# A change to a kernel

A Trainium2 kernel in raw Bass. Each change is traced through the code before it is run; then its result is given, and at the end why.

## The inputs

From the reference program:

~~~python
D_MODEL = 1024
BATCH = 1
SEQ = 512
DEPTH = 2
CONF_WIDTH = 512
CONF_KERNEL = 31
SC_WIDTH = 512
SC_KERNEL = 3
MLA_HEADS = 8
QK_NOPE = 64
QK_ROPE = 32
V_HEAD = 64
Q_LORA = 384
KV_LORA = 256
MLA_WIDTH = MLA_HEADS * V_HEAD
ROPE_THETA = 10000.0
Q_BLOCK = 128
N_BRANCH = 3
LN_EPS = 1e-5
RMS_EPS = 1e-6
DEEPNORM_ALPHA = (2 * DEPTH) ** 0.25
DEEPNORM_BETA = (8 * DEPTH) ** -0.25
ADA_SCALE = 0.5
IN_SIZES = (2 * CONF_WIDTH, CONF_WIDTH, 3 * SC_WIDTH, SC_WIDTH, Q_LORA, KV_LORA, QK_ROPE, MLA_WIDTH, N_BRANCH * D_MODEL)
D_IN = 2 * CONF_WIDTH + CONF_WIDTH + 3 * SC_WIDTH + SC_WIDTH + Q_LORA + KV_LORA + QK_ROPE + MLA_WIDTH + N_BRANCH * D_MODEL
CTX_LEN = 256
GRID_W = 64
N_MIXERS = 2
EXPAND = 2
D_INNER = EXPAND * D_MODEL
MLSTM_HEADS = 4
MLSTM_HEAD_DIM = D_INNER // MLSTM_HEADS
CHUNK = 64
CONV_K = 3
FOURIER_GROUPS = 8
FOURIER_GROUP_DIM = D_INNER // FOURIER_GROUPS
N_MLSTM_LAYERS = (DEPTH + 1) // 2
N_FOURIER_LAYERS = DEPTH // 2
EPS = 1e-6
H = MLSTM_HEADS
def setup_inputs(seed=0):
    out = dict(first_inputs(seed))
    for name, value in second_inputs(seed + 1).items():
        if name != "x":
            out[name + "_2"] = value
    return out
def setup_inputs(seed=0):
    import zlib
    import numpy as np
    out = dict(_drawn_inputs(seed))
    spreads = {}
    factors = {'b_ada': 8.0,
     'conv_a_w': 2.808,
     'conv_a_b': 8.0,
     'ln_a_g': 8.0,
     'ln_a_b': 8.0,
     'q_norm_g': 8.0,
     'kv_norm_g': 8.0,
     'w_uq': 8.0,
     'w_ukv': 4.372,
     'w_c_out': 4.558,
     'm_conv_b_2': 3.446,
     'm_b_i_2': 8.0}
    for name, (base, spread) in spreads.items():
        noise = np.random.default_rng([zlib.crc32(name.encode()), seed]).standard_normal(out[name].shape)
        drawn = base * np.exp(spread * noise) if base else spread * noise
        out[name] = __import__('jax').numpy.asarray(drawn.astype(out[name].dtype))
    for name, factor in factors.items():
        out[name] = (out[name] * factor).astype(out[name].dtype)
    return out
~~~

## The kernel

This version passes the check below. Parts that the changes do not touch are left out, as marked.

~~~python
from contextlib import ExitStack
import numpy as np
import concourse.bass as bass
from concourse import mybir
F32 = mybir.dt.float32
F32R = mybir.dt.float32r
I32 = mybir.dt.int32
ACT = mybir.ActivationFunctionType
ALU = mybir.AluOpType
AX = mybir.AxisListType.X
D = 1024
KT = D // 128
S = 512
# ... lines 14 to 22 left out
SM_SCALE = (NOPE + ROPE) ** -0.5
# ... lines 24 to 31 left out
FG = 8
FD = E2 // FG
# ... lines 34 to 37 left out
RING = 3
Q_BANK = (4, 5, 0, 1)
KV_BANK = (3, 6)
U_TMP = (0, 1, 3)
ADA_PARTS = 3 * D // S
# ... lines 43 to 51 left out
FIRST_VEC = _at = 3 * KT
# ... lines 53 to 65 left out
NVEC = _at
# ... lines 67 to 80 left out
def program(nc, io, known):
    ctx = ExitStack()
    with ctx:
# ... lines 84 to 91 left out
        R_H, R_U, R_W = 0, 16 * KB, 48 * KB
        R_ADA, R_L, R_B = 84 * KB, 92 * KB, 122 * KB
        R_T, R_Q, R_V, R_C = 138 * KB, 148 * KB, 180 * KB, 196 * KB
        T = 2 * KB
        x = at(R_H, [128, KT, S])
        uH, uL = at(R_U, [128, KT, S], F32R), at(R_U + 16 * KB, [128, KT, S], F32R)
        w_raw = [at(R_W + 4 * KB * i, [128, BLK]) for i in range(RING)]
        w_hi = [at(R_W + 4 * KB * (RING + i), [128, BLK], F32R) for i in range(RING)]
        w_lo = [at(R_W + 4 * KB * (2 * RING + i), [128, BLK], F32R) for i in range(RING)]
        ADA_RING = 8
        ada_raw = [at(o, [128, S]) for o in (R_ADA, R_ADA + T, R_T + 3 * T, R_T + 4 * T, *(R_Q + (6 + i) * T for i in range(2)),
                                             *(R_Q + (14 + i) * T for i in range(2)))]
        W_ADA = 256
        SHIFT, SCALE = 0, 1
# ... lines 106 to 112 stand in the diff
        def raw_of(b): return own_raw[b] if b in own_raw else w_raw[b % RING]
        def hi_of(b): return own_hi[b] if b in own_hi else w_hi[b % RING]
        def lo_of(b): return own_lo[b] if b in own_lo else w_lo[b % RING]
        q_lat, kv_lat = at(R_L, [128, 3, S]), at(R_L + 3 * T, [128, 2, S])
        qnH, qnL = at(R_L + 5 * T, [128, 3, S], F32R), at(R_L + 8 * T, [128, 3, S], F32R)
        knH, knL = at(R_L + 11 * T, [128, 2, S], F32R), at(R_L + 13 * T, [128, 2, S], F32R)
        PA = TAPS_A - 1
# ... lines 120 to 124 left out
        tmp = [at(R_T + T * i, [128, S]) for i in range(5)]
# ... lines 126 to 136 left out
        vec = at(R_C + 2 * T, [128, NVEC])
# ... lines 138 to 142 left out
        ada = at(o_small + 384, [128, 5, 3 * KT])
        o_small += 384 + 480 + 32
        eps_ln, eps_rms = at(o_small, [128, 1]), at(o_small + 32, [128, 1])
        scale1 = at(o_small + 64, [128, 2, KT])
# ... lines 147 to 156 left out
        banks = [ctx.enter_context(nc.psum_tensor(f"bank{i}", [128, 512], F32)) for i in range(8)]
        x_park = nc.dram_tensor("x_park", [KT, 128, S], F32, kind="Internal").ap()
        pe_done, act_done, dve_done = sem("pe_done"), sem("act_done"), sem("dve_done")
        weights_hi, weights_lo = sem("weights_hi"), sem("weights_lo")
        raw_landed = [sem(f"raw_landed{i}") for i in range(RING)]
        ada_landed = [sem(f"ada_landed{i}") for i in range(ADA_RING)]
        shift_landed, scale_landed = ([[sem(f"{n}_landed{g}{half}") for half in range(2)] for g in range(4)] for n in ("shift", "scale"))
        own_landed, first_vec_landed = sem("own_landed"), sem("first_vec_landed")
        ada_sums, ada_taken = sem("ada_sums"), sem("ada_taken")
        c_landed, vec_landed, consts_landed, pos_landed = (sem(f"{n}_landed") for n in ("c", "vec", "consts", "pos"))
        x_landed = [sem(f"x_landed{i}") for i in range(KT)]
# ... lines 168 to 260 left out
        P, A, Dn = cp.when, ca.when, cd.when
        def V(name, l=0, j=0, n=1):
            return vec[:, VEC[name, l] + j:VEC[name, l] + j + n]
# ... lines 264 to 289 left out
        ADA_DONE = [[max(m for m, t in enumerate(tiles) if t == k) for k in range(len(order))] for tiles, order in zip(ADA_TILE, ADA_ORDER)]
# ... lines 291 to 293 left out
        @block.sync
        def _(sp):
            def first_block(b):
                sp.dma_start(raw_of(b)[:], io["blocks"][b]).then_inc(own_landed if b in own_raw else raw_landed[b % RING], 16)
            def first_shift(g, half):
                tiles = io["w_ada"][8 * (g // 2) + 4 * half:8 * (g // 2) + 4 * half + 4].rearrange("t p c -> p t c")
# ... lines 300 to 316 stand in the diff
                sp.wait_ge(weights_lo, b + 1)
                sp.dma_start(w_raw[slot][:], io["blocks"][b + RING]).then_inc(raw_landed[slot], 16)
            def load_product(l, k):
                n = ADA_BEFORE[l] + k
                sp.dma_start(ada_raw[n % ADA_RING][:], io["w_ada"][ADA_ORDER[l][k]]).then_inc(ada_landed[n % ADA_RING], 16)
            def load_products(l, at):
                if at == ADA_FIRST:
                    sp.wait_ge(pe_done, P(l, "s", len(UNITS) - 1))
# ... lines 325 to 327 left out
                for k in range(len(ADA_ORDER[l]) - ADA_RING):
                    if at == ADA_AT[l][ADA_DONE[l][k]] + 1:
                        sp.wait_ge(ada_sums, len(ADA_PRODUCTS[0]) * l + ADA_DONE[l][k] + 1)
                        load_product(l, k + ADA_RING)
            for l in range(L1):
# ... lines 333 to 336 left out
                with sp.Fori(first // RING if l else 2, (first + ADA_FIRST) // RING) as i:
# ... lines 338 to 342 left out
            for n, source in enumerate(A_SOURCE):
                b = BASE_A - RING + n
                sp.wait_ge(weights_lo, b + 1)
                sp.dma_start(w_raw[b % RING][:], io["blocks"][source]).then_inc(raw_landed[b % RING], 16)
            with sp.Fori(BASE_B // RING - 1, NBLOCKS // RING - 1) as i:
# ... lines 348 to 350 left out
        def _(pool):
# ... lines 352 to 365 left out
            for b in range(B_UKV(0)):
                pool.wait_ge(weights_hi, b + 1)
                for i in range(0, BLK, POOL_PIECE):
                    part = slice(i, i + POOL_PIECE)
                    low = pool.tensor_tensor(lo_of(b)[:, part], raw_of(b)[:, part], hi_of(b)[:, part].bitcast(F32), ALU.subtract)
# ... lines 371 to 397 left out
        def _(act):
            split = [0]
            def split_to(n):
                while split[0] < min(n, NBLOCKS):
                    b = split[0]
                    if b in own_raw:
                        act.wait_ge(own_landed, 16)
                    elif b % RING == 0 and b:
                        act.wait_ge(raw_landed[0], 16 * (b // RING))
                    else:
                        act.wait_ge(raw_landed[b % RING], 16 * (b // RING + 1))
                    if b - RING == AB["gates", 0]:
                        act.wait_ge(dve_done, Dn("gate_w", 0))
                    elif b >= 2 * RING:
                        act.wait_ge(pe_done, P("block", b - (2 * RING if b < 3 * RING else RING)))
                    if b in UKV_BLOCKS:
                        act.activation(w_hi[b % RING][:].rearrange("p (t h c) -> p t h c", t=2, h=HEADS),
                                       by_head(w_raw[b % RING]).rearrange("p h t c -> p t h c"), ACT.Copy).then_inc(weights_hi, 1)
# ... lines 416 to 460 stand in the diff
                act.wait_ge(dve_done, Dn(l, "x_norm", j))
                act.activation(x[:, j, :], x[:, j, :], ACT.Identity, bias=V("ln_b", l, j)).then_inc(act_done, a(l, "y", j))
            def u_high(l, j):
                act.wait_ge(dve_done, Dn(l, "u", j))
                if j == 0:
                    act.wait_ge(pe_done, P("block", B_Y(l - 1) + 35))
                act.activation(uH[:, j, :], tmp[U_TMP[j % 3]][:], ACT.Identity, bias=scale1[:, 1, j:j + 1]).then_inc(act_done, a(l, "uH", j))
            def norm_squares(tiles, js, cols, label, tmp=tmp, ready=None):
                for j in js:
# ... lines 470 to 474 left out
                    act.activation(tmp[j % n][:, 0:cols], tiles[:, j, :], ACT.Square).then_inc(act_done, a(*label, "sq", j))
# ... lines 476 to 481 left out
            def norm_std(cols, n, label, tmp=tmp, bank=3):
# ... lines 483 to 485 left out
                act.activation(tmp[2][:, 0:cols], banks[bank][:, 0:cols], ACT.Sqrt, bias=eps_rms[:], scale=1.0 / (128 * n))\
                    .then_inc(act_done, a(*label, "std"))
            def norm_high(hi, j, cols, shift, label, tmp=tmp):
                act.wait_ge(dve_done, Dn(*label, "scaled", j))
                act.activation(hi[:, j, :], tmp[3 + j % 2][:, 0:cols], ACT.Identity, bias=shift).then_inc(act_done, a(*label, "uH", j))
            def x_source(l, i): return io["x"][i] if l == 0 else x_park[i]
            for l in range(L1):
# ... lines 493 to 498 left out
                def evac(dst, bank, label, step, func=ACT.Copy, **kw):
                    act.wait_ge(pe_done, P(*label))
                    act.activation(dst, bank, func, **kw).then_inc(act_done, a(*label))
                    if step is not None:
                        split_to(step + 1 + RING)
                def square(dst, src, label, j, free):
                    if free is not None:
                        act.wait_ge(pe_done, P(*free))
                    act.wait_ge(act_done, A(l, label, j))
                    act.activation(dst, src, ACT.Square).then_inc(act_done, a(l, label + "_sq", j))
                for j in range(3):
                    made_ahead = l and j == 1
                    evac(q_lat[:, j, :], banks[(0, 1, 4)[j]][:], (l, "q_lat", j), B_QL(l) + j if l and j != 1 else None)
                    if made_ahead:
                        for i in range(KT):
# ... lines 514 to 523 stand in the diff
                    act.wait_ge(dve_done, Dn("rope_angle"))
                    act.activation(rope[64:128, :], tmp[4][64:128, :], ACT.Sin).then_inc(act_done, a("rope_sin"))
                    root_ahead()
                    split_to(2 * RING + 1)
                act.wait_ge(pe_done, P(l, "q_sq", 2))
                act.activation(tmp[2][:, 0:128], banks[2][:, 0:128], ACT.Sqrt, bias=eps_rms[:], scale=1.0 / QL).then_inc(act_done, a(l, "q_std"))
                if l:
                    park_layer(l - 1)
                evac(kv_lat[:, 1, :], banks[6][:], (l, "kv_lat", 1), None)
                for j in range(2):
                    square(tmp[j % 2][:], kv_lat[:, j, :], "kv_lat", j, None)
                for j in range(3):
                    act.wait_ge(dve_done, Dn(l, "qn", j))
                    act.activation(qnH[:, j, :], q_lat[:, j, :], ACT.Copy).then_inc(act_done, a(l, "qnH", j))
                split_to(B_KVL(l) + 2 + RING)
                act.wait_ge(pe_done, P(l, "kv_sq", 1))
                act.activation(tmp[0][:], banks[2][:], ACT.Sqrt, bias=eps_rms[:], scale=1.0 / KVL).then_inc(act_done, a(l, "kv_std"))
                act.wait_ge(pe_done, P(l, "k_rope"))
                split_to(B_KR(l) + 1 + RING)
                for h in range(HEADS):
                    evac(qf[0:NOPE, h, :], banks[Q_BANK[h % 4]][0:NOPE, :], (l, "q", h), None)
                    if h in (2, 4):
                        split_to(B_UQ(l) + RING + h // 2)
# ... lines 547 to 550 left out
                for h in range(HEADS):
# ... lines 552 to 554 left out
                    if h == 3:
                        split_to(B_UQ(l) + RING + 3)
                for t in range(4):
                    evac(v_tok[:, t, :], banks[KV_BANK[t % 2]][:], (l, "v", t), None)
                split_to(B_UKV(l) + 2 + RING)
                unit, scored = [0], [0]
                def exp_unit():
# ... lines 562 to 570 left out
                    act.activation(prob[:, u % 2, 0:n], banks[3 + u % 2][:, 0:n], ACT.Exp, bias=nb[:, u % 2:u % 2 + 1],
                                   scale=SM_SCALE, accum_out=rs[:, u % 4:u % 4 + 1]).then_inc(act_done, a(l, "exp", u))
# ... lines 573 to 601 left out
                for j in range(NA):
                    def mid(j=j):
# ... lines 604 to 606 left out
                        act.activation(tmp[j % 2][:], banks[0][:], ACT.Tanh, scale=0.5).then_inc(act_done, a(l, "a2", j))
                        split_to(B_A(l) + 2 * j + 1 + RING)
                    units(2 * j, mid)
                    def mid(j=j):
                        act.wait_ge(pe_done, P(l, "a1", j))
                        split_to(B_A(l) + 2 * j + 2 + RING)
                    units(2 * j + 1, mid)
                for j in range(NA):
                    for k, name in enumerate(("xb", "gc", "gb", "bg")):
                        def mid(j=j, k=k, name=name):
# ... lines 617 to 621 left out
                            if name == "bg":
# ... lines 623 to 626 left out
                                act.activation(tmp[0][:], banks[k % 2][:], ACT.Tanh, scale=0.5).then_inc(act_done, a(l, "bg", j))
                            split_to(B_B(l) + 4 * j + k + 1 + RING)
# ... lines 629 to 631 left out
                for j in range(NA):
                    def mid(j=j):
# ... lines 634 to 638 left out
                        act.activation(tmp[0][:], banks[j % 2][:], ACT.Tanh, scale=0.5).then_inc(act_done, a(l, "ag", j))
                        split_to(B_AG(l) + j + 1 + RING)
                    units(24 + j, mid)
                for j in range(NA):
# ... lines 643 to 647 left out
                    act.activation(tmp[0][:], banks[j % 2][:], ACT.Tanh, scale=0.5).then_inc(act_done, a(l, "cg", j))
                    split_to(B_CG(l) + j + 1 + RING)
# ... lines 650 to 654 left out
                    act.activation(cH[:, j, :], tmp[1][:], ACT.Copy, scale=0.5).then_inc(act_done, a(l, "cH", j))
                def merge_gate(j, k):
# ... lines 657 to 662 left out
                    act.activation(sig[3 * c + k][:], banks[(3 * c + k) % 2][:], ACT.Tanh, scale=0.5)\
                        .then_inc(act_done, a(l, "mg", j, k))
                    split_to(B_Y(l) + 9 * q + 3 * c + k + 1 + RING)
# ... lines 666 to 674 left out
                act.activation(tmp[2][:, 0:128], banks[3][:, 0:128], ACT.Sqrt, bias=eps_ln[:], scale=1.0 / WA).then_inc(act_done, a(l, "a_std"))
                merge_gate(0, 0)
                merge_gate(0, 1)
                for j in range(NA):
# ... lines 679 to 681 left out
                    act.activation(a_acc[:, j, :], a_acc[:, j, :], ACT.Identity, bias=V("ln_a_b", l, j), scale=V("ln_a_g", l, j))\
                        .then_inc(act_done, a(l, "a_affine", j))
                    act.wait_ge(act_done, A(l, "a_affine", j))
                    act.activation(tmp[j % 2][:], a_acc[:, j, :], ACT.Tanh, scale=0.5).then_inc(act_done, a(l, "a_tanh", j))
                merge_gate(0, 2)
                for j in range(NA):
                    act.wait_ge(dve_done, Dn(l, "a_out", j))
                    act.activation(aH[:, j, :], a_acc[:, j, :], ACT.Copy, scale=0.25).then_inc(act_done, a(l, "aH", j))
# ... lines 690 to 695 left out
                for q in range(4):
                    if l == L1 - 1 and q == 1:
                        act.wait_ge(dve_done, Dn(l, "aL", NA - 1))
                        for i in range(KT):
                            act.dma_start(ctx_x[:, i, :], io["ctx"][i]).then_inc(ctx_landed, 16)
# ... lines 701 to 704 left out
                    for c in range(2):
                        for k in range(3):
                            act.wait_ge(pe_done, P(l, "yb", 2 * q + c, k))
                            split_to(B_Y(l) + 9 * q + 6 + (3 * c + k + 1) // 2 + RING)
                        j = 2 * q + c
                        act.wait_ge(dve_done, Dn(l, "m", j))
                        act.activation(mH[:, j, :], sig[3 * c][:], ACT.Copy, scale=0.5).then_inc(act_done, a(l, "mH", j))
                for j in range(KT):
                    act.wait_ge(pe_done, P(l, "wo", j))
                    split_to(B_O(l) + j + 1 + RING)
# ... lines 715 to 728 left out
                    if j in (5, 6):
                        for i in CONTEXT_PART[j]:
                            norm_high(cH2, i, CTX, ada[:, 3, i:i + 1], ("nc",), ctx_tmp)
# ... lines 732 to 738 left out
                if l == L1 - 1:
                    for i in CONTEXT_PART[7]:
                        norm_high(cH2, i, CTX, ada[:, 3, i:i + 1], ("nc",), ctx_tmp)
                act.wait_ge(pe_done, P(l, "x_sq", KT - 1))
                act.activation(tmp[2][:, 0:128], banks[3][:, 0:128], ACT.Sqrt, bias=eps_x[:], scale=1.0 / D).then_inc(act_done, a(l, "x_std"))
            split_to(AB["gates", 0] + 1 + RING)
            for j in range(KT):
# ... lines 746 to 748 left out
                act.activation(sq_t[j % 3][:], x[:, j, :], ACT.Square, bias=V("ln_b", L1 - 1, j)).then_inc(act_done, a("n0", "sq", j))
# ... lines 750 to 752 left out
            for j in range(KT):
                norm_high(uH, j, S, ada[:, 2, j:j + 1], ("n0",))
                if j + KT // 2 < KT:
                    layer_out(L1 - 1, j + KT // 2)
            def xm_out(h, c, middle=None):
# ... lines 758 to 771 left out
                split_to(AB["x", h, c] + 1 + RING)
# ... lines 773 to 839 left out
            for h in range(MH):
# ... lines 841 to 855 left out
                for e in range(NC):
# ... lines 857 to 863 left out
                    if e % 2:
                        split_to(AB["q", h, e // 2] + 1 + RING)
# ... lines 866 to 870 left out
                else:
# ... lines 872 to 875 left out
                    act.dma_start(mask_b[:], io["anticausal"]).then_inc(mask_landed, 16)
                for e in range(NC):
                    act.wait_ge(pe_done, P("k", h, e))
                    latents, context = KEY_BANK[e % 2]
                    act.activation(kH[:, e, CTX:], banks[latents][:], ACT.Copy, scale=DH ** -0.5).then_inc(act_done, a("kH", h, e))
                    act.activation(kH[:, e, 0:CTX], banks[context][:, 0:CTX], ACT.Copy, scale=DH ** -0.5).then_inc(act_done, a("kcH", h, e))
                    if e % 2:
                        split_to(AB["k", h, e // 2] + 1 + RING)
# ... lines 884 to 888 left out
                if more:
# ... lines 890 to 910 left out
                    if h == 0:
                        split_to(AB["gates", 1] + 1 + RING)
# ... lines 913 to 915 left out
                for i in range(4):
                    score_out(h, i)
                    if i == 0:
# ... lines 919 to 921 left out
                        act.activation(g_e[0:8, :], g_e[0:8, :], ACT.Ln, bias=ones[0:8, 0:1]).then_inc(act_done, a("g_ln"))
# ... lines 923 to 925 left out
            act.activation(m_cols[:, :, 2:4, :], m_cols[:, :, 2:4, :], ACT.Exp, scale=-1.0).then_inc(act_done, a("guard"))
# ... lines 927 to 931 left out
            for h in range(MH):
# ... lines 933 to 938 left out
                def weights_dir(i):
# ... lines 940 to 942 left out
                    for k in range(2):
                        bias = m_cols[:, i, k, 4 * k + h:4 * k + h + 1]
                        act.activation(w_dir[:, k, d0:d1], w_dir[:, k, d0:d1], ACT.Exp, bias=bias).then_inc(act_done, a())
                        spans = [(0, d0)] if k == 0 else [(0, CTX), (d1, SEQ)]
                        for lo, hi in spans:
                            if lo < hi:
                                act.activation(w_dir[:, k, lo:hi], g_row[:, k, lo:hi], ACT.Exp, bias=bias).then_inc(act_done, a())
                    ca.also("w_dir", h, i)
                def values(tiles):
                    for t in tiles:
# ... lines 953 to 956 left out
                def o_tanh(i):
                    act.wait_ge(pe_done, P("o", h, i))
                    act.wait_ge(dve_done, Dn("ya", *divmod(NC * h + i - 1, NC)) if h or i else Dn("m_cols"))
                    act.activation(t2[0][:], banks[0][:], ACT.Tanh, scale=0.5).then_inc(act_done, a("o", h, i))
                    split_to(B_Z(h) + 2 * i + 1 + RING)
                def z_tanh(i):
                    act.wait_ge(pe_done, P("z", h, i))
                    act.activation(t2[1][:], banks[1][:], ACT.Tanh, scale=0.5).then_inc(act_done, a("z", h, i))
                    split_to(B_Z(h) + 2 * i + 2 + RING)
# ... lines 966 to 971 left out
                def y_high(c):
# ... lines 973 to 975 left out
                    act.activation(yH[:, c, :], t2[2 + c % 2][:], ACT.Copy, scale=0.25).then_inc(act_done, a("yH", h, c))
# ... lines 977 to 993 left out
                act.activation(h_sd[:], h_mv[:, :, 1], ACT.Sqrt, bias=eps_rms[:]).then_inc(act_done, a("h_std", h))
# ... lines 995 to 1004 left out
                else:
                    act.wait_ge(pe_done, P("h_t", h, NC - 1))
                    act.dma_start(d_raw[:], io["dft"]).then_inc(dft_landed, 16)
                if h == MH - 1:
                    root_ahead()
                for j in range(KT):
# ... lines 1011 to 1015 left out
                    if j % 2:
                        split_to(B_W(h) + j // 2 + 1 + RING)
# ... lines 1018 to 1021 left out
            for j in range(KT):
                norm_high(uH, j, S, ada[:, 4, j:j + 1], ("n1",))
            def fu_evac(g):
                for c in range(2):
# ... lines 1026 to 1029 left out
                    split_to(B_FU(g) + c + 1 + RING)
# ... lines 1031 to 1036 left out
            def fz_evac(g):
# ... lines 1038 to 1040 left out
                act.activation(f_b[:], banks[5][:, 0:HP], ACT.Copy, scale=V("not_first")).then_inc(act_done, a("f_b", g))
                for c in range(2):
# ... lines 1043 to 1045 left out
                    act.activation(f_s[c][:], banks[c][:], ACT.Tanh, scale=0.5).then_inc(act_done, a("fz", g, c))
                    split_to(B_FZ(g) + c + 1 + RING)
            def fy_high(g):
                for c in range(2):
                    act.wait_ge(dve_done, Dn("fy", g, c))
                    act.activation(fyH[:, 2 * g + c, :], f_s[c][:], ACT.Copy, scale=0.5).then_inc(act_done, a("fyH", g, c))
# ... lines 1052 to 1061 left out
            for j in range(KT):
                act.wait_ge(pe_done, P("f_out", j))
                split_to(B_FO + 2 * j + 2 + RING)
                summed_square(("nf",), f_s, j, Dn("x3", j))
            norm_std(S, KT, ("nf",), (f_s[0], f_s[1], f_rstd))
            for j in range(KT):
                act.wait_ge(dve_done, Dn("out", j))
                act.dma_start(io["out"][j], x[:, j, :]).then_inc(out_stored, 16)
            act.wait_ge(out_stored, 16 * KT)
        @block.vector
        def _(dve):
            def wd(*label):
                dve.wait_ge(dve_done, Dn(*label) if label else cd.n)
            def wa(*label):
                dve.wait_ge(act_done, A(*label))
# ... lines 1077 to 1082 left out
            def low_of(scale, dst, src, hi, *label):
                dve.scalar_tensor_tensor(dst, src, scale, hi.bitcast(F32), ALU.mult, ALU.subtract).then_inc(dve_done, d(*label))
# ... lines 1085 to 1092 left out
            def first_sums(g, kind, tiles):
                acc, first = first_acc[g][kind], 0 if kind == SHIFT else BY_PE[g].stop
                for k in tiles:
                    if kind == SCALE and k in BY_PE[g]:
                        continue
                    if k % 4 == 0 or k == first:
                        dve.wait_ge((shift_landed, scale_landed)[kind][g][k // 4], 16)
                    src, c = ada_first[g][kind][k // 4][:, k % 4, :], c_act[:, k, 0:1]
                    if k == first:
                        dve.tensor_scalar(acc[:], src, c, None, ALU.mult).then_inc(dve_done, d())
                    else:
                        wd()
                        dve.scalar_tensor_tensor(acc[:], src, c, acc[:], ALU.mult, ALU.add).then_inc(dve_done, d())
# ... lines 1106 to 1112 left out
            def ada_folded(row, bias, first, n, slot):
                for m in range(4):
                    part, at = slice(32 * m, 32 * (m + 1)), 16 * slot
                    dve.tensor_tensor(ada[part, row, first:first + n], banks[7][part, at + m:at + 4 * n:4],
                                      V("b_ada", bias, first, n)[part, :], ALU.add).then_inc(dve_done, d())
# ... lines 1118 to 1152 left out
            def rope_angle():
                dve.wait_ge(pos_landed, 16)
                ang, turn = tmp[4][64:128, :], tmp[2][64:128, :]
                dve.tensor_copy(ang, tmp[2][64:128, :].bitcast(I32)).then_inc(dve_done, d())
# ... lines 1157 to 1167 left out
                wd()
                dve.tensor_scalar(ang, ang, r_quarter, None, ALU.add).then_inc(dve_done, d())
                wd()
                dve.tensor_scalar(ang, ang, 3.1415925, -3.1415925, ALU.min, ALU.max).then_inc(dve_done, d("rope_angle"))
            def first_out(g):
                wp("first_columns", g)
                dve.tensor_tensor(ada[:, 0, 2 * g:2 * g + 2], banks[7][:, 2 * g:2 * g + 2], V("b_ada", 0, 2 * g, 2), ALU.add).then_inc(dve_done, d())
# ... lines 1175 to 1191 stand in the diff
            first_low(KT - 2)
            first_low(KT - 1)
            def add_square(label, ring, total, j):
                n = len(ring)
                wa(*label, "sq", j)
                wd()
                dve.tensor_tensor(total[:], ring[0][:] if j == 1 else total[:], ring[j % n][:], ALU.add).then_inc(dve_done, d(*label, "added", j))
            def norm_scales(row, g):
                wd()
                dve.tensor_scalar(scale1[:, 0, :], ada[:, row, KT:2 * KT], 1.0, None, ALU.add).then_inc(dve_done, d())
                wd()
                dve.tensor_tensor(scale1[:, 1, :], scale1[:, 0, :], V("norm_g", 0, KT * g, KT), ALU.mult).then_inc(dve_done, d())
# ... lines 1204 to 1211 left out
            def norm_parts(tiles, hi, lo, js, cols, shift, label, tmp=tmp, ready=None, rstd=None):
                def low_part(j):
                    wa(*label, "uH", j)
                    dve.scalar_tensor_tensor(lo[:, j, :], tmp[3 + j % 2][:, 0:cols], shift(j), hi[:, j, :].bitcast(F32),
                                             ALU.add, ALU.subtract).then_inc(dve_done, d(*label, "uL", j))
                for j in js:
                    if j >= 2:
                        wd(*label, "uL", j - 2)
                    if ready:
                        wa(*ready(j))
                    dve.scalar_tensor_tensor(tmp[3 + j % 2][:, 0:cols], tiles[:, j, :], scale1[:, 1, j:j + 1],
# ... lines 1223 to 1228 left out
            def context_parts(js):
                norm_parts(ctx_x, cH2, cL2, js, CTX, lambda i: ada[:, 3, i:i + 1], ("nc",), ctx_tmp)
            def gate_over_alpha(l):
                gate = ada[:, l, 2 * KT:3 * KT]
                wd()
                dve.tensor_scalar(gate, gate, 1.0 / ALPHA, None, ALU.mult).then_inc(dve_done, d())
            def input_scales(l):
                wd()
                dve.tensor_scalar(scale1[:, 1, :], ada[:, l, KT:2 * KT], 1.0, None, ALU.add).then_inc(dve_done, d())
                wd()
                dve.tensor_tensor(scale1[:, 0, :], scale1[:, 1, :], V("ln_g", l - 1, 0, KT), ALU.mult).then_inc(dve_done, d())
                wd()
                dve.tensor_tensor(scale1[:, 1, :], scale1[:, 1, :], V("ln_b", l - 1, 0, KT), ALU.mult).then_inc(dve_done, d())
                wd()
                dve.tensor_tensor(scale1[:, 1, :], scale1[:, 1, :], ada[:, l, 0:KT], ALU.add).then_inc(dve_done, d(l, "input_scales"))
# ... lines 1244 to 1260 left out
            for l in range(L1):
                if l == 0:
                    wd()
                    dve.wait_ge(vec_landed, 16)
# ... lines 1265 to 1270 left out
                for j in range(KT + 1 if l else 0):
                    if j < KT:
                        if j >= 3:
                            wd(l, "uL", j - 3)
                        dve.scalar_tensor_tensor(tmp[U_TMP[j % 3]][:], x[:, j, :], scale1[:, 0, j:j + 1], banks[6][:], ALU.mult, ALU.mult)\
                            .then_inc(dve_done, d(l, "u", j))
                    if j:
                        wa(l, "uH", j - 1)
                        dve.scalar_tensor_tensor(uL[:, j - 1, :], tmp[U_TMP[(j - 1) % 3]][:], scale1[:, 1, j - 1:j], uH[:, j - 1, :].bitcast(F32),
                                                 ALU.add, ALU.subtract).then_inc(dve_done, d(l, "uL", j - 1))
# ... lines 1281 to 1287 left out
                for j in range(3):
                    dve.scalar_tensor_tensor(q_lat[:, j, :], q_lat[:, j, :], V("q_norm_g", l, j), banks[2][:],
                                             ALU.mult, ALU.mult).then_inc(dve_done, d(l, "qn", j))
                for j in range(3):
                    wa(l, "qnH", j)
                    low(qnL[:, j, :], q_lat[:, j, :], qnH[:, j, :], l, "qnL", j)
                products(B_KR(l))
                def turned_keys(bank):
# ... lines 1296 to 1299 left out
                    for half in (slice(64, 96), slice(96, 128)):
                        dve.tensor_tensor(tmp[2][half, :], tmp[3][64:96, :], tmp[4][64:96, :], ALU.add).then_inc(dve_done, d())
# ... lines 1302 to 1495 left out
                for j in range(KT):
# ... lines 1497 to 1500 left out
                    dve.scalar_tensor_tensor(x[:, j, :], banks[j % 2][:], ada[:, l, 2 * KT + j:2 * KT + j + 1], held[:, j, :], ALU.mult, ALU.add)\
# ... lines 1502 to 1527 left out
            norm_parts(x, uH, uL, range(KT), S, lambda j: ada[:, 2, j:j + 1], ("n0",), ready=lambda j: (L1 - 1, "y", j), rstd=banks[5])
# ... lines 1529 to 1531 left out
            def conv(h, c, first=0, last=12):
                w = lambda k: V("m_conv_w", 0, 9 * (NC * h + c) + k)
                bias = V("m_conv_b", 0, NC * h + c)
# ... lines 1535 to 1545 left out
                order = line_steps[:1] + steps[:3] + line_steps[1:2] + steps[3:6] + line_steps[2:] + steps[6:]
                if n == 3:
                    order = line_steps + steps
                for out, src, k in order[first:last]:
                    if out is line and k == 3 or out is grid and k == 0:
                        dve.tensor_scalar(out, src, w(k), bias, ALU.mult, ALU.add).then_inc(dve_done, d())
# ... lines 1552 to 1554 left out
                if last == len(order):
# ... lines 1556 to 1716 left out
            for h in range(MH):
                def values(tiles):
                    for t in tiles:
# ... lines 1720 to 1789 left out
                for j in range(KT):
# ... lines 1791 to 1793 left out
                    dve.scalar_tensor_tensor(x[:, j, :], banks[W_BANK[j % 4]][:], ada[:, 2, 2 * KT + j:2 * KT + j + 1], x[:, j, :],
# ... lines 1795 to 1800 left out
            norm_parts(x, uH, uL, range(KT), S, lambda j: ada[:, 4, j:j + 1], ("n1",), rstd=banks[3])
# ... lines 1802 to 1843 left out
            for j in range(KT):
# ... lines 1845 to 1847 left out
                dve.scalar_tensor_tensor(x[:, j, :], banks[OUT_BANK[j % 2]][:], ada[:, 4, 2 * KT + j:2 * KT + j + 1], x[:, j, :],
# ... lines 1849 to 1854 left out
        def _(pe):
# ... lines 1856 to 1862 left out
            def chunk(out, tiles, label, ends=(), middle=None):
                for n, (b, s, xh, xl) in enumerate(tiles):
                    if n == len(tiles) // 2 and middle:
                        middle()
                    if n == 0 or b != tiles[n - 1][0]:
                        pe.wait_ge(weights_lo, b + 1)
                    wh, wl = w_at(b, s)
                    mm = product(out, wh, wl, xh, xl, n == 0, n == len(tiles) - 1)
                    if b in ends and n + 1 < len(tiles) and tiles[n + 1][0] != b:
                        mm.then_inc(pe_done, p("block", b))
                mm.then_inc(pe_done, p(*label))
                if tiles[-1][0] in ends:
                    cp.also("block", tiles[-1][0])
# ... lines 1876 to 1878 left out
            def u_chunk(bank, b, label, middle=None):
                chunk(bank[:], [(b, k, uH[:, k, :], uL[:, k, :]) for k in range(KT)], label, (b,), middle)
            def first_chunks(out, b, labels, ready, xh=uH, xl=uL):
                for k in range(KT):
                    pe.wait_ge(dve_done, ready(k))
                    for n, bank in enumerate(out):
                        if k == 0:
                            pe.wait_ge(weights_lo, b + n + 1)
                        wh, wl = w_at(b + n, k)
                        mm = product(bank[:], wh, wl, xh[:, k, :], xl[:, k, :], k == 0, k == KT - 1)
                        if k == KT - 1:
# ... lines 1890 to 1897 stand in the diff
                        first_columns(step)
                        continue
                    k, n = step
                    pe.wait_ge(dve_done, Dn(0, "uL", k))
                    if k == 0:
                        pe.wait_ge(weights_lo, n + 1)
                    mm = product(banks[n][:], *w_at(n, k), uH[:, k, :], uL[:, k, :], k == 0, k == KT - 1)
# ... lines 1905 to 1913 left out
            def sum_quarters(bank, tile, first, last, label):
                for j in range(4):
                    mm = pe.matmul(bank[32 * j:32 * j + 32, 0:128], ones[:, 0:32], tile[:, 128 * j:128 * (j + 1)], start=first, stop=last)
                mm.then_inc(pe_done, p(*label))
# ... lines 1918 to 1924 left out
            def keep_busy(bank, n):
                for _ in range(n):
                    pe.matmul(banks[bank][:], ones[:], vec[:, 0:512], start=True, stop=True)
            def context_tile(c, middle=None):
                b = AB["x", 0, c]
                pe.wait_ge(dve_done, Dn("nc", "uL", KT - 1))
# ... lines 1931 to 1935 left out
            def norm_sums(js, cols, label, tmp=tmp, bank=3):
                for j in js:
                    pe.wait_ge(act_done, A(*label, "sq", j))
                    if tmp is sq_t:
                        sum_quarters(banks[bank], sq_t[j % 3], j == 0, j == KT - 1, (*label, "sq", j))
# ... lines 1941 to 1944 left out
            def sums_of_two(label, total, square):
                pe.wait_ge(dve_done, Dn(*label, "added", KT - 2))
                sum_quarters(banks[3], total, True, False, (*label, "sq_first"))
                pe.wait_ge(act_done, A(*label, "sq", KT - 1))
                sum_quarters(banks[3], square, False, True, (*label, "sq", KT - 1))
            def first_columns(g):
                for i in range(2):
                    part, o = slice(128 * i, 128 * (i + 1)), KT + 2 * g + i
                    for k in BY_PE[g]:
                        if i == 0 and k % 4 == 0:
                            pe.wait_ge(scale_landed[g][k // 4], 16)
                        pe.matmul(banks[7][:, o:o + 1], ada_first[g][SCALE][k // 4][:, k % 4, part], c_act[:, k, 0:1],
                                  start=(k == 0), stop=(k == KT - 1))
                    if BY_PE[g].stop < KT:
                        if i == 0:
                            pe.wait_ge(dve_done, Dn("first_acc", g))
                        pe.matmul(banks[7][:, o:o + 1], first_acc[g][SCALE][:, part], ones[:, 0:1], start=False, stop=True)
                pe.wait_ge(dve_done, Dn("first_acc", g))
                for i in range(2):
                    o = 2 * g + i
                    mm = pe.matmul(banks[7][:, o:o + 1], first_acc[g][SHIFT][:, 128 * i:128 * (i + 1)], ones[:, 0:1], start=True, stop=True)
                mm.then_inc(pe_done, p("first_columns", g))
            pe.wait_ge(dve_done, Dn("c_act"))
            for l in range(L1):
# ... lines 1969 to 1973 left out
                if l:
                    first_chunks(banks[0:2], B_QL(l), [(l, "q_lat", j) for j in range(2)], lambda k: Dn(l, "uL", k))
                    u_chunk(banks[4], B_QL(l) + 2, (l, "q_lat", 2))
                    u_chunk(banks[3], B_KVL(l), (l, "kv_lat", 0))
                else:
                    first_four([banks[0], banks[1], banks[4], banks[3]], [*((l, "q_lat", j) for j in range(3)), (l, "kv_lat", 0)])
# ... lines 1980 to 1986 stand in the diff
                pe.wait_ge(act_done, A(l, "q_std"))
                for j in range(2):
                    pe.wait_ge(act_done, A(l, "kv_lat_sq", j))
                    if j == 0:
                        pe.wait_ge(dve_done, Dn(l, "qn", 2))
                    sum_rows(banks[2], tmp[j % 2][:], 2, j, (l, "kv_sq", j))
# ... lines 1993 to 1998 left out
                for h in range(1, HEADS):
# ... lines 2000 to 2002 left out
                    tiles = [(B_UQ(l) + (3 * h + k) // 8, (3 * h + k) % 8, qnH[:, k, :], qnL[:, k, :]) for k in range(3)]
                    ends = [B_UQ(l) + i for i in range(3) if 3 * h <= 8 * i + 7 < 3 * h + 3]
                    chunk(banks[Q_BANK[h % 4]][:], tiles, (l, "q", h), ends)
# ... lines 2006 to 2135 left out
                for j in range(NA):
# ... lines 2137 to 2139 left out
                    sum_quarters(banks[3], tmp[j % 2], j == 0, j == NA - 1, (l, "a_sq", j))
                merge(0, 1, lambda: spread(banks[3], tmp[2], (l, "a")))
                for q in range(4):
# ... lines 2143 to 2146 left out
                    for c in range(2):
                        jj = 2 * q + c
                        for k in range(3):
# ... lines 2150 to 2158 left out
                            b, half = B_Y(l) + 9 * q + 6 + (3 * c + k) // 2, (3 * c + k) % 2
                            xh, xl = ((aH, aL), (bH, bL), (cH, cL))[k]
                            chunk(banks[2 + n % 5][:], [(b, 4 * half + i, xh[:, i, :], xl[:, i, :]) for i in range(NA)],
                                  (l, "yb", jj, k), (b,) if half else ())
# ... lines 2163 to 2173 left out
                for j in range(KT):
                    pe.wait_ge(act_done, A(l, "x_sq", j))
                    sum_quarters(banks[3], sq_t[j % 3], j == 0, j == KT - 1, (l, "x_sq", j))
# ... lines 2177 to 2200 left out
            def xm(h, c):
# ... lines 2202 to 2213 left out
                pair(AB["x", h, c], range(KT), lambda k: (uH[:, k, :], uL[:, k, :]), lambda k: (cH2[:, k, :], cL2[:, k, :]),
# ... lines 2215 to 2238 left out
            for k in range(KT):
                pe.wait_ge(dve_done, Dn("n0", "uL", k))
                for c in range(2):
                    mm = product(banks[c][:], *w_at(AB["x", 0, c], k), uH[:, k, :], uL[:, k, :], k == 0, k == KT - 1)
# ... lines 2243 to 2332 left out
            for h in range(MH):
                def values(tiles):
                    for t in tiles:
# ... lines 2336 to 2447 left out
            first_chunks(banks[0:2], B_FU(0), [("fu", 0, c) for c in range(2)], lambda k: Dn("n1", "uL", k))
# ... lines 2449 to 2484 left out
def block_of(tiles):
    b = np.zeros((128, BLK), np.float32)
    for i, t in enumerate(tiles):
# ... lines 2488 to 2552 left out
def second_blocks(g):
# ... lines 2554 to 2561 left out
    def square(m):
        t = tiles_of(m).reshape(-1, 128, 128)
        return [block_of(t[8 * i:8 * i + 8]) for i in range(2)]
# ... lines 2565 to 2567 left out
    for h in range(MH):
        more = h + 1 < MH
        out += [x_block(h + 1, 0)] if more else []
        out += square(g["m_w_q_2"][0, h]) + square(g["m_w_k_2"][0, h])
# ... lines 2572 to 2578 left out
    order = np.concatenate([np.r_[0:128, 128, 255:128:-1] + FD * q for q in range(FG)])
    w = g["f_w_in_2"][0]
    u, z = tiles_of(w[:, :E2]), tiles_of(w[:, E2:][:, order])
# ... lines 2582 to 2586 left out
    for t in tiles_of(g["f_w_out_2"][0][order]):
# ... lines 2588 to 2605 left out
def layout(inputs):
    g = {k: np.asarray(v) for k, v in inputs.items()}
    vectors = vectors_of(g)
    blocks = [b for l in range(L1) for b in layer_blocks(g, l)]
    blocks += second_blocks(g)
    ada = [w.reshape(KT, 128, ADA_PARTS, S).transpose(2, 0, 1, 3) for w in (*g["w_ada"], *g["w_ada_2"])]
    ada = np.concatenate([a.reshape(-1, 128, S) for a in (ada[0], np.stack([ada[1], ada[3]], axis=1), ada[2])])
# ... lines 2613 to 2625 left out
def kernel(**inputs):
# ... lines 2627 to 2629 left out
    def build(known):
        nc = bacc.Bacc("TRN2", target_bir_lowering=False, num_devices=1)
        io = {n: nc.dram_tensor(n, a.shape, mybir.dt.from_np(a.dtype), kind="ExternalInput").ap() for n, a in arrays.items()}
        io["out"] = nc.dram_tensor("out", (KT, 128, S), F32, kind="ExternalOutput").ap()
# ... lines 2634 to 2638 left out
~~~

## The check

Each version is built for the chip and then run in the instruction-level simulator with its race detector on. The run must end, and the outputs must be finite and agree with the reference within bounds. A version can fail by a data race, a semaphore race, a deadlock, NaN or inf, wrong values, a read of memory that it has not written, or a refusal by the build. The simulator fills memory that was never written with NaN and refuses most reads of bytes that still belong to an earlier tile.

## Change 1, to the kernel above

~~~diff
--- before.py
+++ after.py
@@ -106,7 +106,7 @@
         ada_first = [[[at(o * KB, [128, KT // 2, W_ADA]) for o in pair] for pair in (places[0:2], places[2:4])]
                      for places in ((122, 126, 130, 134), (180, 184, 188, 192), (92, 96, 100, 104), (108, 112, 116, 148))]
         first_acc = [[at(R_ADA + KB * (2 * g + kind), [128, W_ADA]) for kind in range(2)] for g in range(4)]
-        BY_PE = (range(KT), range(2), range(2), range(KT // 2))
+        BY_PE = (range(KT), range(4), range(4), range(6))
         own_raw = {3: at(152 * KB, [128, BLK])}
         own_hi = {b: at((8 * b + 132) * KB, [128, BLK], F32R) for b in range(RING, 2 * RING)}
         own_lo = {b: at((8 * b + 136) * KB, [128, BLK], F32R) for b in range(RING, 2 * RING)}
@@ -300,17 +300,28 @@
                 sp.dma_start(ada_first[g][SHIFT][half][:], tiles[:, :, W_ADA * (g % 2):W_ADA * (g % 2 + 1)]).then_inc(shift_landed[g][half], 16)
             def first_x(j):
                 sp.dma_start(x[:, j, :], io["x"][j]).then_inc(x_landed[j], 16)
+            def first_scale(g, half):
+                tiles = io["w_ada"][16 + 8 * (g // 2) + 4 * half:16 + 8 * (g // 2) + 4 * half + 4].rearrange("t p c -> p t c")
+                sp.dma_start(ada_first[g][SCALE][half][:], tiles[:, :, W_ADA * (g % 2):W_ADA * (g % 2 + 1)]).then_inc(scale_landed[g][half], 16)
             sp.dma_start(c_in[:], io["c_cols"]).then_inc(c_landed, 16)
             first_block(0)
             for g in range(4):
-                first_shift(g, 0)
-                first_shift(g, 1)
+                if g == 0:
+                    first_shift(g, 0)
+                    first_shift(g, 1)
+                else:
+                    for half in range(2):
+                        first_shift(g, half)
+                        first_scale(g, half)
                 first_x(2 * g)
-                if g == 0:
-                    first_block(2)
+                first_x(2 * g + 1)
+                if g < 2:
+                    first_block(2 + g)
             for b in range(RING + 1, 2 * RING):
                 sp.wait_ge(weights_lo, b - RING + 1)
                 first_block(b)
+            sp.dma_start(tmp[2][:].bitcast(I32), io["positions"].partition_broadcast(128)).then_inc(pos_landed, 16)
+            sp.dma_start(vec[:, FIRST_VEC:], io["vectors"][:, FIRST_VEC:]).then_inc(vec_landed, 16)
             sp.dma_start(ident[:], io["ident"]).then_inc(consts_landed, 16)
             sp.dma_start(mask[:], io["causal"]).then_inc(consts_landed, 16)
             def load_block(b, slot):
@@ -416,45 +427,32 @@
                     else:
                         act.activation(hi_of(b)[:], raw_of(b)[:], ACT.Copy).then_inc(weights_hi, 1)
                     split[0] += 1
-            def first_scale(g, half):
-                tiles = io["w_ada"][16 + 8 * (g // 2) + 4 * half:16 + 8 * (g // 2) + 4 * half + 4].rearrange("t p c -> p t c")
-                act.dma_start(ada_first[g][SCALE][half][:], tiles[:, :, W_ADA * (g % 2):W_ADA * (g % 2 + 1)]).then_inc(scale_landed[g][half], 16)
-            def first_x(j):
-                act.dma_start(x[:, j, :], io["x"][j]).then_inc(x_landed[j], 16)
-            def first_block(b):
-                act.dma_start(raw_of(b)[:], io["blocks"][b]).then_inc(own_landed if b in own_raw else raw_landed[b % RING], 16)
+            def first_scale(half):
+                tiles = io["w_ada"][16 + 4 * half:16 + 4 * half + 4].rearrange("t p c -> p t c")
+                act.dma_start(ada_first[0][SCALE][half][:], tiles[:, :, 0:W_ADA]).then_inc(scale_landed[0][half], 16)
             def first_u(j):
                 if j % 2 == 0:
                     act.wait_ge(dve_done, Dn("first_out", j // 2))
                 act.wait_ge(x_landed[j], 16)
                 act.activation(uH[:, j, :], x[:, j, :], ACT.Identity, bias=ada[:, 0, j:j + 1], scale=scale1[:, 0, j:j + 1])\
                     .then_inc(act_done, a(0, "uH", j))
-                if j >= 3:
-                    act.wait_ge(dve_done, Dn(0, "uL", j - 3))
-                act.activation(tmp[U_TMP[j % 3]][:], x[:, j, :], ACT.Identity, bias=ada[:, 0, j:j + 1], scale=scale1[:, 0, j:j + 1])\
-                    .then_inc(act_done, a(0, "u", j))
+                if j < KT - 2:
+                    if j >= 3:
+                        act.wait_ge(dve_done, Dn(0, "uL", j - 3))
+                    act.activation(tmp[U_TMP[j % 3]][:], x[:, j, :], ACT.Identity, bias=ada[:, 0, j:j + 1], scale=scale1[:, 0, j:j + 1])\
+                        .then_inc(act_done, a(0, "u", j))
             act.dma_start(vec[:, 0:FIRST_VEC], io["vectors"][:, 0:FIRST_VEC]).then_inc(first_vec_landed, 16)
-            first_block(1)
-            first_scale(0, 0)
-            first_scale(0, 1)
-            first_x(1)
+            act.dma_start(raw_of(1)[:], io["blocks"][1]).then_inc(raw_landed[1], 16)
+            first_scale(0)
+            first_scale(1)
             act.wait_ge(c_landed, 16)
             act.activation(c_t[:], c_in[:], ACT.Tanh, scale=0.5).then_inc(act_done, a("c_tanh"))
-            first_block(3)
-            for g in (1, 2):
-                first_scale(g, 0)
-                first_scale(g, 1)
-                first_x(2 * g + 1)
             split_to(2)
-            first_scale(3, 1)
-            first_scale(3, 0)
-            first_x(KT - 1)
-            act.dma_start(tmp[2][:].bitcast(I32), io["positions"].partition_broadcast(128)).then_inc(pos_landed, 16)
-            act.dma_start(vec[:, FIRST_VEC:], io["vectors"][:, FIRST_VEC:]).then_inc(vec_landed, 16)
             for j in range(KT):
-                if j == 2:
-                    split_to(RING + 1)
+                if j in (2, 4):
+                    split_to(RING + j // 2 - 1)
                 first_u(j)
+            split_to(2 * RING)
             def root_ahead():
                 act.activation(spare[:], eps_rms[:], ACT.Sqrt).then_inc(act_done, a())
             def layer_out(l, j):
@@ -514,10 +512,9 @@
                             layer_out(l - 1, i)
                         split_to(B_QL(l) + j + 1 + RING)
                 if l == 0:
-                    split_to(2 * RING)
                     evac(kv_lat[:, 0, :], banks[3][:], (l, "kv_lat", 0), None)
                 for j in range(3):
-                    square(tmp[j % 2][:], q_lat[:, j, :], "q_lat", j, (l, "q_sq", j - 2) if j >= 2 else None)
+                    square(tmp[U_TMP[j]][:], q_lat[:, j, :], "q_lat", j, None)
                 if l:
                     evac(kv_lat[:, 0, :], banks[3][:], (l, "kv_lat", 0), B_KVL(l))
                 else:
@@ -1175,17 +1172,25 @@
                 dve.tensor_tensor(scale1[:, 0, 2 * g:2 * g + 2], banks[7][:, KT + 2 * g:KT + 2 * g + 2], scale1[:, 1, 2 * g:2 * g + 2], ALU.add)\
                     .then_inc(dve_done, d("first_out", g))
             def first_low(j):
-                wa(0, "u", j)
+                if j < KT - 2:
+                    wa(0, "u", j)
+                else:
+                    wd()
+                    dve.wait_ge(x_landed[j], 16)
+                    dve.tensor_scalar(tmp[U_TMP[j % 3]][:], x[:, j, :], scale1[:, 0, j:j + 1], ada[:, 0, j:j + 1], ALU.mult, ALU.add)\
+                        .then_inc(dve_done, d())
+                    wd()
+                    wa(0, "uH", j)
                 low(uL[:, j, :], tmp[U_TMP[j % 3]][:], uH[:, j, :], 0, "uL", j)
             dve.wait_ge(first_vec_landed, 16)
             dve.tensor_scalar(scale1[:, 1, :], V("b_ada", 0, KT, KT), 1.0, None, ALU.add).then_inc(dve_done, d())
             wd()
             for g in range(4):
                 if g:
-                    first_sums(g, SHIFT, range(0, 3 if g > 1 else 0))
+                    first_sums(g, SHIFT, range(KT // 2))
                     first_low(2 * g - 2)
                     first_low(2 * g - 1)
-                first_sums(g, SHIFT, range(3 if g > 1 else 0, KT))
+                first_sums(g, SHIFT, range(KT // 2 if g else 0, KT))
                 first_sums(g, SCALE, range(KT))
                 cd.also("first_acc", g)
                 first_out(g)
@@ -1890,8 +1895,8 @@
                             mm.then_inc(pe_done, p(*labels[n]))
                             cp.also("block", b + n)
             def first_four(banks, labels):
-                order = [0, (0, 0), (1, 0), (0, 1), (1, 1), 1, (0, 2), (1, 2), (2, 0), (3, 0), (2, 1), (3, 1), 2, (2, 2), (3, 2),
-                         *((k, 3) for k in range(4)), (4, 0), (5, 0), (4, 1), 3, (5, 1), (4, 2), (5, 2), (4, 3), (5, 3),
+                order = [0, (0, 0), (1, 0), (0, 1), (1, 1), (0, 2), (1, 2), 1, (2, 0), (3, 0), (2, 1), (3, 1), (2, 2), (3, 2), 2,
+                         *((k, 3) for k in range(4)), *((4, n) for n in range(4)), (5, 0), (5, 1), 3, (5, 2), (5, 3),
                          *((k, n) for k in (6, 7) for n in range(4))]
                 for step in order:
                     if step in range(4):
@@ -1980,7 +1985,7 @@
                     u_chunk(banks[6], B_KVL(l) + 1, (l, "kv_lat", 1))
                 for j in range(3):
                     pe.wait_ge(act_done, A(l, "q_lat_sq", j))
-                    sum_quarters(banks[2], tmp[j % 2], j == 0, j == 2, (l, "q_sq", j))
+                    sum_quarters(banks[2], tmp[U_TMP[j]], j == 0, j == 2, (l, "q_sq", j))
                 if l:
                     u_chunk(banks[6], B_KVL(l) + 1, (l, "kv_lat", 1), turn)
                 u_chunk(banks[7], B_KR(l), (l, "k_rope"), None if l else turn)
~~~

### Trace

1. Hunks in order.
- H1: `BY_PE` becomes ranges of 8, 4, 4, 6, which splits the scale products between PE and DVE.
- H2: SP now issues every `first_x`, `first_scale` for g = 1..3, block 3, positions and the tail of `vec`. It touches `x_landed`, `scale_landed`, `own_landed`, `pos_landed`, `vec_landed`.
- H3: ACT keeps the `vec` head, block 1 and the g = 0 scales. `u` is made only for j < 6, and the splits move to j = 2, j = 4 and after the loop.
- H4: `split_to(2 * RING)` goes from layer 0. The `q_lat` squares go to `tmp[0]`, `tmp[1]`, `tmp[3]`, with no PE wait.
- H5: DVE makes u for j = 6, 7, and the shift sums split at 4.
- H6: `first_four` order. H7: PE reads `tmp[U_TMP[j]]`.

2. H1, PE side. `for k in BY_PE[g]` waits `scale_landed[g][k // 4]` at k = 0 and, for g = 0 and g = 3, at k = 4. The g = 3 run is k = 0..5 with `start=(k == 0)`, then one matmul of `first_acc[3][SCALE]` with `start=False, stop=True`. Column i = 0 is finished before i = 1 starts, so the bank-wide clear of written bits, which the Trainium skill's PSUM page gives for a first matmul, cannot hit an open group in bank 7. The finished column keeps its data.

3. H1, DVE side. For SCALE, `first` is `BY_PE[g].stop`: 4, 4, 6. For g = 3, k = 6 fails `k % 4 == 0`, but `k == first` makes it wait `scale_landed[3][1]`. It initialises acc with `tensor_scalar`, and k = 7 accumulates after `wd()`. For g = 0 every k is skipped and the PE column needs no acc. The halves add up to eight products each time.

4. H2, destinations. Do the reissued DMAs cover bytes in use? x is 0..16 KB. The g = 1 tiles are 180..196, g = 2 92..108, g = 3 108..120 and 148..152. Block 3 is 152..156, and own hi/lo are 156..180. `first_acc` is 84..92. tmp is 138..148, and positions take `tmp[2]`, 142..144, which `U_TMP = (0, 1, 3)` avoids. All are disjoint.

5. H2, semaphores. Each `scale_landed[g][half]`, `x_landed[j]` and `own_landed` gets one increment of 16 in this opening phase. `raw_landed[1]` gets block 1 from ACT and block 4 from SP. SP issues block 4 after `weights_lo` ≥ 2, which follows ACT's split of block 1 and so its wait for 16. Block 5 into `w_raw[2]` waits `weights_lo` ≥ 3, likewise after block 2 was consumed. No wait can be met by the wrong increment.

6. H2, late positions and `vec`. SP reaches them after `weights_lo` 3. Readers wait on `pos_landed` in `rope_angle` and on `vec_landed` at DVE's layer 0 start. The early `V("b_ada", …)` reads follow `first_vec_landed`, which ACT still fills. The semaphores gate the data whichever queue issues it.

7. H3 and H6 together: is there a cycle? Tuples are (k, n), and block n is needed when k = 0. PE starts with columns 0, then (0,0), (1,0), (0,1), (1,1), all on blocks 0 and 1 from `split_to(2)`. Now (0,2) waits `weights_lo` ≥ 3 before columns 1. ACT splits block 2 at j = 2 by `split_to(RING + j // 2 - 1)` = `split_to(3)`, and this precedes `first_u(2)`, whose wait on `first_out(1)` is the one that needs columns 1. Before that point ACT needs only `first_out(0)`. No cycle here.

8. Middle trip. After columns 1, `first_u(2)` and `first_u(3)` run; the latter waits uL 0, done in DVE's g = 1 trip before its SCALE sums. DVE at g = 2 does `first_low(2)`, `first_low(3)`, which serve (2,0)..(3,2). Columns 2 then wait `first_acc` 2. (0,3) needs `weights_lo` 4, and ACT's `split_to(4)` at j = 4 stands before `first_u(4)`. Block 3 waits only `own_landed`, issued by SP at g = 1 with no wait ahead of it.

9. Last trip. (4,n), (5,0), (5,1) need uL 4 and uL 5, which DVE makes at g = 3 before the remaining sums. ACT's `first_u(4)` and `first_u(5)` wait uL 1 and uL 2, already made. Columns 3 then release `first_out(3)` and `first_u(6)`. ACT's final `split_to(6)` needs blocks 4 and 5, which SP issues on `weights_lo` 2 and 3. All 32 pairs occur once, k = 0 first and k = 7 last in each bank.

10. Bank 7 reuse. Columns g + 1 start writing before their `first_acc` wait. Has DVE finished reading columns g? Before step 1, PE waited uL 0, which needs ACT's u, which needs `first_out(0)`. Before step 2, uL 2 implies `first_out(1)`. Before step 3, uL 4 implies `first_out(2)`. So no collision.

11. H5, the new DVE product. `dve.tensor_scalar(tmp[U_TMP[j % 3]][:], x[:, j, :], scale1…, ada…, ALU.mult, ALU.add)` takes two [P, 1] fp32 scalars, the same dtype as the Trainium skill's VectorE page asks. j = 6 writes `tmp[0]` and j = 7 `tmp[1]`. Their last readers are DVE's own uL 3 and uL 4, covered by `wd()`, which also covers `scale1` and `ada` from `first_out(3)`. x is covered by `dve.wait_ge(x_landed[j], 16)`.

12. The second `wd()` covers the product before `low`, and `wa(0, "uH", j)` covers uH. ACT no longer records (0, "u", 6) or (0, "u", 7); the changed `first_low` asks for them only when j < 6. Rounding of mult then add may differ from ACT's, but uL is taken against the same tmp value, so uH + uL still represents u closely. ACT's last reads of `scale1` and `ada` are in uH 7, which uL 7 waits for.

13. H4, `tmp[3]`. Its previous users are u and uL 2 and 5, and in layer 1 also uH 2 and 5. In both layers ACT evacuates `q_lat` 0..2 before squaring, and PE made `q_lat` after waiting every uL, so DVE's reads of `tmp[3]` are over. It is also the address of `ada_raw[2]` (R_T + 3T). Loads for a layer's products wait `P(l, "s", …)` at `ADA_FIRST`, after this phase, and layer 1's u already uses `tmp[3]` before it.

14. After PE reads `tmp[3]`, who writes it next? `turned_keys` uses it; its writing lines are left out. It is defined after the `qn` loop, which needs the spread bank 2, hence `q_std`, hence ACT's wait on `q_sq` 2. `tmp[0]` and `tmp[1]` are rewritten by the `kv_lat` squares after the same wait. The dropped wait on `q_sq` 0 guarded only the old reuse of `tmp[0]`. H7 reads the same index that H4 writes.

15. H4, moved split. Blocks 4 and 5 are now split before `q_lat` evacuation. Their hi/lo are own buffers at 164..180, and b < 6 takes no PE wait. `split_to(2 * RING + 1)` later finds the counter at 6, as before.

16. Weighing: the riskiest access is DVE's direct read of x, `scale1` and `ada` into `tmp[0]`/`tmp[1]`, closed by `wd()` with `dve.wait_ge(x_landed[j], 16)`. The riskiest order is (0,2) ahead of columns 1, closed by `split_to(3)` before `first_u(2)`. No fault was found in the printed lines; left-out users of x or `tmp[3]` are the remaining doubt. The forecast is a pass.

Verdict before the run: it passes the check (chance of passing: 88 in 100).

### Result

The version passed the check. It also gave the right result on a Trainium2 chip.

## Why change 1 passed

A near version failed with a data race:

~~~text
RaceCondition: Single-core race (core 0)
READ(t1_0_49) without proper synchronization with prior op WRITE(t1_0_49) that updates x_landed6 to 16, but this READ only waited on x_landed6 >= 0. The prior op is SDMA packets on HWDGE queue of SP (qSPDynamicHW) engines 0,1,2,3,4,5,6,7,8,9,10,11,12,13,14,15 (#24 on engine 0).
Prior Instruction I-268 :  SP DMACopy out=[dt.float32@t1_0_49_set+3072:[[4096, 128], [1, 512]]] in=[dt.float32@x_set+393216:[[512, 128], [1, 512]]] queue=qSPDynamicHW mode=Copy oob_is_err=True cce_op=AluOpType.bypass single_packet=False ant_dge_precooked=True  update:S[x_landed6]+=16
[cut]
~~~

From that version to this one:

~~~diff
--- before.py
+++ after.py
@@ -1177,4 +1177,5 @@
                 else:
                     wd()
+                    dve.wait_ge(x_landed[j], 16)
                     dve.tensor_scalar(tmp[U_TMP[j % 3]][:], x[:, j, :], scale1[:, 0, j:j + 1], ada[:, 0, j:j + 1], ALU.mult, ALU.add)\
                         .then_inc(dve_done, d())
~~~

The change makes DVE a direct reader of x. For j = 6 and 7 `first_low` computes u itself with `dve.tensor_scalar(tmp[U_TMP[j % 3]][:], x[:, j, :], …)`, while SP's DMA fills `x[:, j, :]` and raises only `x_landed[j]`. In the kernel before the change, ACT read x after its own `act.wait_ge(x_landed[j], 16)`, and DVE took only the results, ordered by `wa(0, "u", j)`.

The new branch drops that wait. The leading `wd()` covers only earlier DVE work, and `wa(0, "uH", j)` comes after the read. The added `dve.wait_ge(x_landed[j], 16)` is therefore what orders the read after the landing.

The near version lacks exactly that line. Its message names the write, I-268, an SP copy that updates `x_landed6` to 16, and a read that waited on `x_landed6 >= 0`. The cut text does not name the reader; by the one-line difference it is very likely the `tensor_scalar` for j = 6. The rule comes from the message: the read needs a synchronised wait on the write. The Trainium skill's DMA page agrees that only the full 16 means all data landed.

The other risk, `(0, 2)` ahead of columns 1, closes because `split_to(3)` stands before `first_u(2)`.

The trace in hindsight. The forecast was right. Step 11 decided it: it names `dve.wait_ge(x_landed[j], 16)` as the cover for the new read, the line whose absence failed in the near version. Recounted: tiles and own buffers in step 4, thresholds 2 and 3 in step 5, splits 3 and 4 in steps 7 and 8, and the 32 pairs in step 9 all agree. Step 14 rested partly on left-out lines for the next writer of `tmp[3]`; the pass settles that doubt, and the doubt about unseen users of x, for the simulator. The chip run gave the right result.

To carry over. When work moves to another engine that now reads a DMA's destination directly, check that the read is ordered after the landing, for example by this engine's wait before the read on the DMA's semaphore for the full count (16 here), or on an increment that follows another engine's wait for it; a wait that covers only its own earlier work, or one placed after the read, does not cover it.
